# A change to a kernel

A Trainium2 kernel in Tile. Each change is traced through the code before it is run; then its result is given, and at the end why.

## The inputs

From the reference program:

~~~python
D_MODEL = 1024
BATCH = 1
SEQ = 512
DEPTH = 2
N_MIXERS = 2
HEAD_DIM = 64
ATTN_HEADS = D_MODEL // HEAD_DIM
ATTN_WIDTH = ATTN_HEADS * HEAD_DIM
DILATED_GROUPS = ((128, 1), (512, 4), (2048, 16))
N_GROUPS_A = len(DILATED_GROUPS)
ATTN_IN_COLS = 3 * N_GROUPS_A * ATTN_WIDTH + ATTN_WIDTH
REL_BUCKETS = 32
REL_MAX_DIST = 2048
SSM_WIDTH = D_MODEL
SSM_GROUP = 16
SSM_N_GROUPS = SSM_WIDTH // SSM_GROUP
SSM_STATE = 64
N_ATTN_LAYERS = (DEPTH + 1) // 2
N_SSM_LAYERS = DEPTH // 2
EPS = 1e-6
NEG = -1e30
DEPTH_2 = 4
N_MIXERS_2 = 3
N_A = (DEPTH_2 + 2) // N_MIXERS_2
N_B = (DEPTH_2 + 1) // N_MIXERS_2
N_C = DEPTH_2 // N_MIXERS_2
DA_HEADS = 8
DA_HEAD_DIM = 64
DA_QK = 2 * DA_HEADS * DA_HEAD_DIM
DA_V = DA_HEADS * 2 * DA_HEAD_DIM
HG_EXPAND = 128
HG_HEADS = D_MODEL // HG_EXPAND
HG_KDIM = HG_EXPAND
HG_VDIM = D_MODEL // HG_HEADS
HG_FDIM = HG_HEADS * HG_KDIM
HG_CHUNK = 64
SW_Q_HEADS = 16
SW_KV_HEADS = 2
SW_HEAD_DIM = 64
SW_GROUP = SW_Q_HEADS // SW_KV_HEADS
def setup_inputs(seed=0):
    out = dict(first_inputs(seed))
    for name, value in second_inputs(seed + 1).items():
        if name != "x":
            out[name + "_2"] = value
    return out
def setup_inputs(seed=0):
    import zlib
    import numpy as np
    out = dict(_drawn_inputs(seed))
    spreads = {}
    factors = {'ssm_a_re': 8.0,
     'ssm_b_glu': 8.0,
     'hg_lower_bound_2': 8.0,
     'da_subln_2': 8.0,
     'hg_gnorm_2': 8.0,
     'sw_sinks_2': 8.0}
    for name, (base, spread) in spreads.items():
        noise = np.random.default_rng([zlib.crc32(name.encode()), seed]).standard_normal(out[name].shape)
        drawn = base * np.exp(spread * noise) if base else spread * noise
        out[name] = jnp.asarray(drawn.astype(out[name].dtype))
    for name, factor in factors.items():
        out[name] = (out[name] * factor).astype(out[name].dtype)
    return out
~~~

## The kernel

This version passes the check below. Parts that the changes do not touch are left out, as marked.

~~~python
import math
from contextlib import ExitStack
from itertools import chain
import numpy as np
import concourse.bass as bass
import concourse.tile as tile
from concourse import mybir
from concourse._compat import with_exitstack
F32 = mybir.dt.float32
F32R = mybir.dt.float32r
ACTF = mybir.ActivationFunctionType
ALU = mybir.AluOpType
AX = mybir.AxisListType
P = 128
S = 512
D = 1024
TB = S // P
KT = D // P
ALPHA = 8.0 ** 0.25
BIG = 1e30
def run(steps):
    for _ in steps:
        pass
def together(active, n):
    for _ in range(n):
        for g in list(active):
            if next(g, active) is active:
                active.remove(g)
        yield
def weave(main, fill, n, of, after=0):
    i = j = 0
    for _ in main:
        i += 1
        while j < n and j * of < (i - after) * n:
            j += 1
            next(fill, None)
class Core:
    def __init__(self, ctx, tc):
        self.tc = tc
        nc = self.nc = tc.nc
        def pool(name, bufs, **k):
            return ctx.enter_context(tc.tile_pool(name=name, bufs=bufs, **k))
        PS = bass.MemoryType.PSUM
        self.const = pool("const", 1)
        self.wraw = pool("wraw", 2)
        self.whi = pool("whi", 3)
        self.wlo = pool("wlo", 3)
        self.t2p = pool("t2p", 8)
        self.gp = pool("gp", 16)
        self.pp = None
        self.sm = pool("sm", 4)
        self.dram = pool("dram", 1, space=bass.MemoryType.DRAM)
        self.ps_mm = pool("ps_mm", 3, space=PS)
        self.ps_sc = pool("ps_sc", 2, space=PS)
        self.ps_tr = pool("ps_tr", 2, space=PS)
        self.ps_av = pool("ps_av", 1, space=PS)
        self.n = 0
        ones = self.const.tile([P, P], F32, name="ones")
        self.ident = self.const.tile([P, P], F32, name="ident")
        nc.gpsimd.memset(ones, 1.0)
        nc.gpsimd.affine_select(out=self.ident, in_=ones, pattern=[[-1, P]], compare_op=ALU.is_equal,
                                fill=0.0, base=0, channel_multiplier=1)
        self.mhalf = self.const.tile([P, 4], F32, name="mhalf")
        nc.gpsimd.memset(self.mhalf, -0.5)
        self.xh = self.const.tile([P, KT, S], F32R, name="xh")
        self.xl = self.const.tile([P, KT, S], F32R, name="xl")
# ... lines 67 to 72 stand in the diff
    def close_tables(self):
        while self.bg is not None:
            self.tick()
        self.side.close()
        self.pp = self.side.enter_context(self.tc.tile_pool(name="pp", bufs=6, side="right"))
    def tb1(self, shape, name, bufs=1, tag=None):
        return self.tb.tile(shape, F32, tag=tag or name, name=self.nm(name), bufs=bufs)
    def tick(self):
        self.ticks += 1
        if self.bg is None or self.ticks <= 1:
            return
        if next(self.bg, True):
            self.bg = None
    def nm(self, s):
        self.n += 1
        return f"{s}_{self.n}"
    def g(self, shape, dt=F32, name="g", pool=None):
        return (pool or self.gp).tile(shape, dt, tag="g", name=self.nm(name))
    def t2(self, shape, dt=F32, name="t"):
        return self.t2p.tile(shape, dt, tag="t2", name=self.nm(name))
    def small(self, shape, name, bufs=None):
        return self.sm.tile(shape, F32, tag=name, name=self.nm(name), bufs=bufs)
    def psum(self, shape, pool, name="ps"):
        return pool.tile(shape, F32, tag="ps", name=self.nm(name))
    def bcast(self, vec, name="bc"):
        t = self.g([P, vec.shape[0]], name=name, pool=self.pp)
        self.nc.sync.dma_start(out=t, in_=vec.partition_broadcast(P))
        return t
    def split(self, src, hi, lo):
# ... lines 102 to 107 stand in the diff
            n = w.shape[1]
            self.nc.sync.dma_start(out=raw[:, :, c:c + n], in_=w.rearrange("(k p) c -> p k c", p=P))
            c += n
        hi = self.whi.tile([P, kt, cols], F32R, tag="w", name=self.nm("wh"))
        lo = self.wlo.tile([P, kt, cols], F32R, tag="w", name=self.nm("wl"))
        self.split(raw, hi, lo)
        return hi, lo
    def mm3(self, ps, a, b, start, stop):
        nc = self.nc
        nc.tensor.matmul(ps, lhsT=a[0], rhs=b[0], start=start, stop=False)
        nc.tensor.matmul(ps, lhsT=a[0], rhs=b[1], start=False, stop=False)
        nc.tensor.matmul(ps, lhsT=a[1], rhs=b[0], start=False, stop=stop)
    def xT(self, k, sl):
        return self.xh[:, k, sl], self.xl[:, k, sl]
    def projF(self, *a, **k):
        run(self.projF_steps(*a, **k))
    def projF_steps(self, pieces, cols, epi, X=None):
        X = X or self.xT
        wh, wl = self.chunk(pieces, KT, cols)
        for m in range(cols // P):
            ps = self.psum([P, S], self.ps_mm, "mm")
            ms = slice(m * P, m * P + P)
            for k in range(KT):
                self.mm3(ps, (wh[:, k, ms], wl[:, k, ms]), X(k, slice(0, S)), k == 0, k == KT - 1)
                if k == KT // 2 - 1:
                    yield
            epi(m, ps)
            yield
    def projF_halves(self, *a, **k):
        run(self.projF_halves_steps(*a, **k))
    def projF_halves_steps(self, ws, epis):
        ch = [self.chunk(w if isinstance(w, list) else [w], KT, 256) for w in ws]
        pss = [[self.psum([P, S], pool, "mm") for m in range(2)] for pool in (self.ps_sc, self.ps_mm)]
        for hf in range(2):
            ts = slice(hf * 256, hf * 256 + 256)
            for c in range(2):
                for m in range(2):
                    ms = slice(m * P, m * P + P)
                    for k in range(KT):
                        self.mm3(pss[c][m][:, ts], (ch[c][0][:, k, ms], ch[c][1][:, k, ms]), self.xT(k, ts),
                                 k == 0, k == KT - 1)
                    if hf == 1:
                        epis[c](m, pss[c][m])
                    yield
    def projT(self, *a):
        run(self.projT_steps(*a))
    def projT_steps(self, w, epi):
        toks = [slice(i * P, i * P + P) for i in range(TB)]
        wh, wl = self.chunk([w], KT, 256)
        for tp in range(2):
            ps = self.psum([P, 2, 256], self.ps_mm, "mm")
            for j in range(2):
                for k in range(KT):
                    self.mm3(ps[:, j, :], self.xT(k, toks[2 * tp + j]), (wh[:, k, :], wl[:, k, :]),
                             k == 0, k == KT - 1)
                if j == 0:
                    yield
            epi(tp, ps)
            yield
    def down(self, *a, **k):
        run(self.down_steps(*a, **k))
    def down_steps(self, X, w, epi):
        ch = [self.chunk([w[:, n * 512:n * 512 + 512]], 4, 512) for n in range(2)]
        for tb in range(TB):
            for n in range(2):
                ps = self.psum([P, 512], self.ps_mm, "mm")
                for k in range(4):
                    self.mm3(ps, X(k, slice(tb * P, tb * P + P)), (ch[n][0][:, k, :], ch[n][1][:, k, :]),
                             k == 0, k == 3)
                epi(tb, n, ps)
                yield
# ... lines 179 to 191 left out
    def sigmoid(self, out, x):
        A = self.nc.scalar.activation
        A(out=out, in_=x, func=ACTF.Exp, scale=-1.0)
        A(out=out, in_=out, func=ACTF.Ln, bias=1.0)
# ... lines 196 to 204 left out
    def moments(self, x):
        st = self.small([P, 2, 6], "bnst")
        mv = self.small([P, 2], "bnmv")
        for c in range(2):
            self.nc.vector.bn_stats(out=st[:, c, :], in_=x[:, c * 512:(c + 1) * 512])
        self.nc.vector.bn_aggr(out=mv, in_=st)
# ... lines 211 to 214 left out
    def rms_rstd(self, x, ms=None):
        if ms is None:
# ... lines 217 to 231 left out
    def residual(self, tb, n, ps, first):
        sl = slice(n * 512, n * 512 + 512)
        h = self.h[tb]
        if first:
# ... lines 236 to 239 left out
    def out_proj(self, G, w, ln_g, ln_b):
        yield from self.down_steps(G, w[0:512], lambda tb, n, ps: self.residual(tb, n, ps, True))
        gb, bb = self.bcast(ln_g, "lng"), self.bcast(ln_b, "lnb")
        def epi(tb, n, ps):
# ... lines 244 to 247 left out
        yield from self.down_steps(lambda k, ts: G(4 + k, ts), w[512:], epi)
    def ffn(self, w_up, w_down, ln_g, ln_b, p, w_ple):
        nc = self.nc
        us = {}
        def up(st):
            us[st] = []
            def epi(m, ps):
                if m == 0:
                    us[st].append((self.g([P, 2, S], F32R, "uh"), self.g([P, 2, S], F32R, "ul")))
# ... lines 257 to 260 left out
                self.split(u, us[st][-1][0][:, m, :], us[st][-1][1][:, m, :])
            ws = [w_up[:, st * 512 + c * 256:st * 512 + c * 256 + 256] for c in range(2)]
            if st == 0:
                self.projF_halves(ws, [epi, epi])
            else:
                for w in ws:
                    self.projF([w], 256, epi)
        def down(st, done=None):
            def epi(tb, n, ps):
                self.residual(tb, n, ps, st == 0)
                if done and n == 1:
                    done(tb)
            self.down(lambda k, ts: (us[st][k // 2][0][:, k % 2, ts], us[st][k // 2][1][:, k % 2, ts]),
                      w_down[st * 512:st * 512 + 512], epi)
            del us[st]
        up(0)
        for st in range(1, 8):
            up(st)
            down(st - 1)
        pp = self.ple_prepare(p)
# ... lines 281 to 300 left out
    def ple_product(self, ph, pl, w_ple):
        wh, wl = self.chunk([w_ple], 2, 1024)
        e = [self.g([P, D], name="ple") for _ in range(TB)]
        for tb in range(TB):
            ts = slice(tb * P, tb * P + P)
            for n in range(2):
                ns = slice(n * 512, n * 512 + 512)
                ps = self.psum([P, 512], self.ps_sc, "mm")
                for k in range(2):
                    self.mm3(ps, (ph[:, k, ts], pl[:, k, ts]), (wh[:, k, ns], wl[:, k, ns]), k == 0, k == 1)
                self.nc.scalar.copy(e[tb][:, ns], ps)
        return e
    def ple(self, e, w_gate, last, out=None):
        nc = self.nc
        for c in range(4):
            cs = slice(c * 256, c * 256 + 256)
            def epi(tp, ps):
# ... lines 318 to 327 left out
            self.projT(w_gate[:, cs], epi)
    def bias_operands(self, rel_bias, onehot, L):
# ... lines 330 to 332 left out
        nc.scalar.dma_start(out=rb[0:32, :], in_=rel_bias)
# ... lines 334 to 353 left out
    def pair_scores(self, products, bias, lo, nm, l, seed):
        nc = self.nc
        ps = self.psum([P, 2, 256], self.ps_sc, "sc")
        s = self.t2([P, 2, 256], name="s")
        for e in range(2):
            products(e, ps[:, e, :])
            nc.vector.tensor_tensor_reduce(out=s[:, e, lo:], in0=ps[:, e, :256 - lo], in1=bias[:, e, lo:], scale=1.0,
                                           scalar=seed[:, e:e + 1] if seed is not None else 3e38,
                                           op0=ALU.add, op1=ALU.min, accum_out=nm[:, e:e + 1])
            nc.scalar.activation(out=s[:, e, lo:], in_=s[:, e, lo:], func=ACTF.Exp, scale=-1.0,
                                 bias=nm[:, e:e + 1], accum_out=l[:, e:e + 1])
        return s
    def pair_turn(self, s, lo, copy):
        ps = self.psum([P, 2, 2, P], self.ps_tr, "tr")
# ... lines 368 to 386 left out
    def dilated(self, w_in, d1, g_out, rest):
        nc = self.nc
        def col(which, g, q):
            c0 = which * 3072 + g * 1024 + q * 256
            return w_in[:, c0:c0 + 256]
# ... lines 392 to 396 left out
        def project_v(qd, g, t):
            t["v", g] = V = self.g([P, TB, 256], name="v")
            if g == 0:
                yield from self.projT_steps(col(2, 0, qd),
                                            lambda tp, ps: nc.scalar.copy(V[:, 2 * tp:2 * tp + 2, :], ps))
                return
            def epi(m, ps):
# ... lines 404 to 411 left out
            yield from self.projF_steps([col(2, g, qd)], 256, epi)
        def with_late(steps):
            while True:
                n = len(late)
                if next(steps, steps) is steps:
# ... lines 417 to 421 left out
        def project_q(qd, g, t):
# ... lines 423 to 426 left out
            def epi(m, ps):
# ... lines 428 to 430 left out
            yield from self.projF_steps([col(0, g, qd)], 256, epi)
        def project_k(qd, g, t):
            t["k", g] = K = self.g([P, 2, S], name="k")
            yield from self.projF_steps([col(1, g, qd)], 256,
                                        lambda m, ps: nc.vector.tensor_copy(dst(K, m, g), view(ps, g)))
        def project_z(qd, t):
            t["z"] = zs = self.g([P, 2, S], name="zs")
            yield from self.projF_steps([w_in[:, 9216 + qd * 256:9472 + qd * 256]], 256,
                                        lambda m, ps: self.silu(zs[:, m, :], ps))
        def bias(qd, t):
            t["b0"] = self.g([P, 4, 256], name="b0")
            self.bias_tile(t["b0"], d1, 4 * qd, 4, 127, 256)
        def attend(qd, g, t):
            st = t["st", g] = self.small([P, TB, 2, 4], f"st{g}", 2)
# ... lines 445 to 449 left out
            def scores(i):
                u, m = divmod(i, 2)
                us, hs = slice(u * P, u * P + P), slice(2 * m, 2 * m + 2)
                def products(e, ps):
                    if g == 0:
                        k0 = max(0, u - 1) * P
                        nc.tensor.matmul(ps[:, :u * P + P - k0], lhsT=t["q", 0][m][:, e, us],
                                         rhs=t["k", 0][:, m, k0:u * P + P], start=True, stop=True)
                        return
                    for i in range(2):
                        nc.tensor.matmul(ps[:, i * P:i * P + P], lhsT=t["q", 1 + i][m][:, e, us],
                                         rhs=t["k", 1 + i][:, m, us], start=True, stop=True)
                return self.pair_scores(products, b[:, hs, :], lo(i), st[:, u, 0, hs], st[:, u, 1, hs], None)
# ... lines 463 to 480 left out
        def merge(qd, t):
            st0, st1, O0, O1, zs = t["st", 0], t["st", 1], t["O", 0], t["O", 1], t["z"]
# ... lines 483 to 486 left out
            for i, (st, other, O) in enumerate(sides):
# ... lines 488 to 498 left out
            for x8, (st, other, O) in zip(x8s, sides):
# ... lines 500 to 504 left out
                nc.vector.tensor_tensor(out=mn, in0=st[:, :, 0, :], in1=po[:, :, 0, :], op=ALU.min)
                nc.vector.tensor_tensor(out=e[:, 0], in0=mn, in1=st[:, :, 0, :], op=ALU.subtract)
                nc.vector.tensor_tensor(out=e[:, 1], in0=mn, in1=po[:, :, 0, :], op=ALU.subtract)
                nc.scalar.activation(out=e, in_=e, func=ACTF.Exp)
                den = self.small([P, TB, 4], "den", 2)
                nc.vector.tensor_tensor(out=den, in0=e[:, 1], in1=po[:, :, 1, :], op=ALU.mult)
                nc.vector.tensor_tensor(out=mn, in0=e[:, 0], in1=st[:, :, 1, :], op=ALU.mult)
                nc.vector.tensor_tensor(out=den, in0=den, in1=mn, op=ALU.add)
                nc.vector.reciprocal(out=den, in_=den)
                nc.vector.tensor_tensor(out=den, in0=den, in1=e[:, 0], op=ALU.mult)
                Ov = O.rearrange("p u (h d) -> p (u h) d", d=64)
                nc.vector.tensor_tensor(out=Ov, in0=Ov,
                                        in1=den.rearrange("p u (h o) -> p (u h) o", o=1).to_broadcast([P, 16, 64]),
                                        op=ALU.mult)
            yield
            for m in range(2):
                ms = slice(m * P, m * P + P)
                p0 = self.psum([P, TB, P], self.ps_tr, "tr")
                p1 = self.psum([P, TB, P], self.ps_tr, "tr")
                for u in range(TB):
                    self.trans(p0[:, u, :], O0[:, u, ms])
                for u in range(TB):
                    self.trans(p1[:, u, :], O1[:, u, ms])
                t = self.t2([P, S])
                nc.scalar.copy(t, p0.rearrange("p u t -> p (u t)"))
                tv = t.rearrange("p (j r) -> p r j", r=4)
                nc.vector.tensor_tensor(out=tv, in0=tv, in1=p1, op=ALU.add)
                nc.vector.tensor_tensor(out=t, in0=t, in1=zs[:, m, :], op=ALU.mult)
                self.split(t, hi[:, m, :], lo[:, m, :])
                yield
        now = {}
        bias(0, now)
        for f in (project_v, project_q, project_k):
            run(f(0, 0, now))
        for qd in range(4):
            nxt = {}
            fill = with_late(chain(*(f(qd, g, now) for g in (1, 2) for f in (project_v, project_q, project_k))))
            weave(attend(qd, 0, now), fill, 24, 9)
            run(fill)
            for n in "qkv":
                del now[n, 0]
            if qd < 3:
                fill = chain(project_z(qd, now), project_v(qd + 1, 0, nxt), project_q(qd + 1, 0, nxt))
                weave(attend(qd, 1, now), fill, 12, 10)
                run(fill)
                bias(qd + 1, nxt)
                fill = project_k(qd + 1, 0, nxt)
                weave(merge(qd, now), fill, 4, 4)
                run(fill)
                now = nxt
        self.close_tables()
# ... lines 556 to 562 stand in the diff
        for tb in range(TB):
            rs = self.rms_rstd(self.h[tb])
            nc.vector.scalar_tensor_tensor(out=self.h[tb], in0=self.h[tb], scalar=rs, in1=gb,
                                           op0=ALU.mult, op1=ALU.mult)
# ... lines 567 to 573 stand in the diff
        self.h = [self.g([P, D], name="h", pool=pool) for _ in range(TB)]
        for tb in range(TB):
            queue.dma_start(out=self.h[tb], in_=x[tb * P:tb * P + P])
# ... lines 577 to 583 stand in the diff
        for st in range(2):
            if st == 1:
                gb = self.bcast(post_g)
                nb = self.bcast(next_g) if next_g is not None else None
                self.load_h(x, nc.gpsimd, pool=self.pp if nb is None else None)
            def epi(tb, n, ps):
                sl = slice(n * 512, n * 512 + 512)
                if st == 0:
                    nc.scalar.copy(y[tb][:, sl], ps)
                    return
                nc.vector.tensor_tensor(out=y[tb][:, sl], in0=y[tb][:, sl], in1=ps, op=ALU.add)
                if n == 0:
                    ms[tb] = self.small([P, 2], "ms")
                self.mean_sq(y[tb][:, sl], ms[tb][:, n:n + 1])
                if n == 0:
                    return
                rs = self.rms_rstd(y[tb], ms[tb])
                h = self.h[tb]
                nc.vector.scalar_tensor_tensor(out=y[tb], in0=y[tb], scalar=rs, in1=gb, op0=ALU.mult, op1=ALU.mult)
                nc.vector.tensor_tensor(out=h, in0=h, in1=y[tb], op=ALU.add)
                if nb is None:
                    self.to_x(h, tb)
                    return
                if spill is not None:
                    nc.gpsimd.dma_start(out=spill[tb * P:tb * P + P], in_=h)
# ... lines 609 to 615 stand in the diff
        nc.gpsimd.dma_start(out=lt, in_=lam.partition_broadcast(P))
        lam2 = self.small([P, 2], "lam2", 1)
        junk = self.t2([P, 2, 64], name="lj")
        for i in range(2):
            nc.vector.tensor_tensor_reduce(out=junk[:, i, :], in0=lt[:, 2 * i, :], in1=lt[:, 2 * i + 1, :], scale=1.0,
                                           scalar=0.0, op0=ALU.mult, op1=ALU.add, accum_out=lam2[:, i:i + 1])
        nc.scalar.activation(out=lam2, in_=lam2, func=ACTF.Exp)
        nlam = self.small([P, 1], "nlam", 1)
        nc.vector.tensor_tensor(out=nlam, in0=lam2[:, 1:2], in1=lam2[:, 0:1], op=ALU.subtract)
        nc.vector.tensor_scalar(out=nlam, in0=nlam, scalar1=-lam_init, scalar2=None, op0=ALU.add)
        sub = self.small([P, 128], "sub", 1)
        nc.gpsimd.dma_start(out=sub, in_=subln.partition_broadcast(P))
        nc.vector.tensor_scalar(out=sub, in0=sub, scalar1=1.0 - lam_init, scalar2=None, op0=ALU.mult)
        def project(qd, out):
            cs = lambda i, n: w_in[:, i * 1024 + qd * 256 + n.start:i * 1024 + qd * 256 + n.stop]
            V = self.g([P, TB, 256], name="v")
            yield from self.projT_steps(cs(2, slice(0, 256)),
                                        lambda tp, ps: nc.scalar.copy(V[:, 2 * tp:2 * tp + 2, :], ps))
            for m in range(2):
                bt = self.g([P, 2, S], name="bt")
                self.bias_tile(bt, d2, 4 * qd + 2 * m, 2, 127, S)
                q, kh, kl = (self.g([P, 2, S], F32R, n) for n in ("q", "kh", "kl"))
                epi = lambda i, ps: (self.pack_k(ps, kh, kl) if i else self.pack_q(ps, q))
                ms = slice(m * P, m * P + P)
                yield from self.projF_steps([cs(0, ms), cs(1, ms)], 256, epi)
                out.append((bt, q, kh, kl, V))
        def scores(bt, Q, Kh, Kl, V, u, m):
            nk = u * P + P
            nm, l = self.small([P, 2], "nm"), self.small([P, 2], "l")
            ss = []
            for e in range(2):
                ps = self.psum([P, S], self.ps_sc, "sc")
                s = self.t2([P, S], name="s")
                self.packed_scores(ps[:, :max(nk, 256)], Q[:, e, u * P:nk], Kh[:, e, :], Kl[:, e, :],
                                   slice(0, max(nk, 256)))
                nc.vector.tensor_tensor_reduce(out=s[:, :nk], in0=ps[:, :nk], in1=bt[:, e, S - nk:], scale=1.0,
                                               scalar=3e38, op0=ALU.add, op1=ALU.min, accum_out=nm[:, e:e + 1])
                nc.scalar.activation(out=s[:, :nk], in_=s[:, :nk], func=ACTF.Exp, scale=-1.0,
                                     bias=nm[:, e:e + 1], accum_out=l[:, e:e + 1])
                ss.append(s)
            r1, f2 = self.small([P, 2], "r1"), self.small([P, 1], "f2")
            nc.vector.reciprocal(out=r1, in_=l)
            nc.vector.tensor_tensor(out=f2, in0=l[:, 0:1], in1=r1[:, 1:2], op=ALU.mult)
            nc.vector.tensor_tensor(out=f2, in0=f2, in1=nlam, op=ALU.mult)
            a = ss[0]
            nc.vector.scalar_tensor_tensor(out=a[:, :nk], in0=ss[1][:, :nk], scalar=f2, in1=a[:, :nk],
                                           op0=ALU.mult, op1=ALU.add)
# ... lines 663 to 680 left out
        def attend(qd, qkv):
            late, ots = {}, {}
            for i in range(8 + 3):
# ... lines 684 to 694 left out
                if i >= 4 and i % 2 == 0:
                    m, w = divmod(i // 2 - 2, 2)
                    ts = slice(256 * w, 256 * w + 256)
                    self.put(ots.pop(i // 2 - 2), *(g[:, m, ts] for g in g_out[qd]))
                yield
        self.heads_by_quarters(project, attend, rest, 14, 11, 0, 1)
    def put(self, ot, hi, lo):
        ps = self.psum([P, 2, P], self.ps_tr, "tr")
# ... lines 703 to 721 left out
        self.nc.tensor.matmul(ps, lhsT=q, rhs=kh[:, ks], start=True, stop=False)
        self.nc.tensor.matmul(ps, lhsT=q, rhs=kl[:, ks], start=False, stop=True)
    def heads_by_quarters(self, project, attend, rest, n, period, tail, after):
        qkv, active = [], []
        run(project(0, qkv))
        for qd in range(4):
            nxt = []
            fill = project(qd + 1, nxt) if qd < 3 else rest
# ... lines 730 to 734 left out
            run(fill)
            qkv = nxt
    def swa(self, w_in, sinks, d2, g_out, rest):
# ... lines 738 to 750 left out
        k0, k1 = w_in[:, 1024:1088], w_in[:, 1088:1152]
        def project(qd, out):
# ... lines 753 to 755 left out
            w, q_epi = [w_in[:, qd * 256:qd * 256 + 256]], lambda m, ps: self.pack_q(ps, Q[m])
            if qd:
                yield from self.projF_steps(w, 256, q_epi)
            else:
                yield from self.projF_halves_steps([[k0, k0, k1, k1], w], [
                    lambda m, ps: self.split(ps, Kh[:, m, :], Kl[:, m, :]), q_epi])
                yield from self.projF_steps([w_in[:, 1152:1280]], 128, v_epi)
            out += b0, Q
        def attend(qd, bq):
# ... lines 765 to 787 left out
            def values(i, pt):
# ... lines 789 to 796 left out
                if m == 1:
                    us = slice(u * P, u * P + P)
                    self.split(po.pop(u), g_out[qd][0][:, :, us], g_out[qd][1][:, :, us])
            return self.attend_pairs(8, scores, lo, values)
        self.heads_by_quarters(project, attend, rest, 20, 10, 0, 0)
    def pairs(self):
        return [(self.g([P, 2, S], F32R, "gh"), self.g([P, 2, S], F32R, "gl")) for _ in range(4)]
    def of_pairs(self, G):
        return lambda k, ts: (G[k // 2][0][:, k % 2, ts], G[k // 2][1][:, k % 2, ts])
# ... lines 806 to 809 left out
        ps = self.psum([P, 4, 8], self.ps_av, "lb")
# ... lines 811 to 814 left out
        mx, sm = t[:, 0, :], t[:, 1, :]
# ... lines 816 to 827 left out
    def hgrn(self, w_in, gnorm, lower, masks, g_out, rest):
# ... lines 829 to 838 left out
        def project(qd, out):
            cs = lambda i: w_in[:, i * 1024 + qd * 256:i * 1024 + qd * 256 + 256]
            q, k, G, V = (self.g([P, 2, S], name=n) for n in "qkGv")
            sg = self.g([P, 2, S], name="sg", pool=self.pp)
            V = V.rearrange("p a (u c) -> p (a u) c", c=256)
            def f_epi(m, ps):
                h = 2 * qd + m
                f = G[:, m, :]
# ... lines 847 to 853 left out
            if qd:
                yield from self.projF_steps([cs(1)], 256, f_epi)
                yield from self.projF_steps([cs(0)], 256, q_epi)
            else:
                yield from self.projF_halves_steps([cs(1), cs(0)], [f_epi, q_epi])
            yield from self.projT_steps(cs(2), lambda tp, ps: nc.scalar.copy(V[:, 2 * tp:2 * tp + 2, :], ps))
            yield from self.projF_steps([cs(3)], 256, lambda m, ps: self.silu(sg[:, m, :], ps))
            out += q, k, G, V, sg
        def attend(qd, t):
            q, k, G, V, sg = t
            heads = [self.hgrn_head(q[:, m, :], k[:, m, :], G[:, m, :], V[:, :, m * P:m * P + P], sg[:, m, :], gn, mk,
                                    g_out[qd][0][:, m, :], g_out[qd][1][:, m, :]) for m in range(2)]
            for i in range(16):
                next(heads[0], None)
                if i >= 6:
                    next(heads[1], None)
                yield
        self.heads_by_quarters(project, attend, rest, 16, 13, 3, 4)
    def hgrn_head(self, q, k, G, V, sg, gn, mk, out_h, out_l):
        nc = self.nc
        A = self.t2([P, TB, P], name="A")
        Gt = G.rearrange("p (u t) -> p u t", t=P)
        cut = lambda a, h: a.rearrange("p (b t) -> p b t", t=2 * h)
        def prepare(i):
            h = 64 >> i
            U = self.t2([P, S], name="U")
            Gv, Uv = cut(G, h), cut(U, h)
# ... lines 881 to 899 left out
        ps = self.psum([P, TB, P], self.ps_sc, "lv")
        for u in range(TB):
            us = slice(u * P, u * P + P)
            nc.tensor.matmul(ps[:, u, :], lhsT=k[:, us], rhs=q[:, us], start=True, stop=True)
        nc.vector.tensor_tensor(out=A, in0=ps, in1=self.ident[:, None, :].to_broadcast([P, TB, P]), op=ALU.mult)
        yield
        for i in range(1, 7):
# ... lines 907 to 923 left out
            if i == 3:
                ps = self.psum([P, 3, P], self.ps_av, "st")
# ... lines 926 to 933 left out
        Q, o, t = G, q, k
        nc.scalar.activation(out=Q, in_=G, func=ACTF.Exp)
# ... lines 936 to 952 left out
        ps = self.psum([P, TB, P], self.ps_tr, "tr")
# ... lines 954 to 970 left out
    def s5_tables(self, T, a_re, a_im, log_dt, b_re, b_im, c_re, c_im, d_skip):
        nc = self.nc
        V = nc.vector
        NG, NA, W = 64, 9, 7
        T.update({n: self.dram.tile(s, F32, name="s5" + n) for n, s in (
            ("mi", [8, P, 8, P]), ("mo", [8, P, 8, P]), ("w", [8, P, 8, P]), ("ct", [8, P, S]), ("st", [8, P, S]))})
        def sc(name, n=NG):
            return self.tb1([P, n], name)
        are, aim, dt, x = sc("are"), sc("aim"), sc("dt"), sc("ax")
# ... lines 980 to 1134 left out
        def rotations(ft, hf):
            ws = slice(8 * ft + 4 * hf, 8 * ft + 4 * hf + 4)
            ct, st, t = (self.tb1([P, 4, 64], "w", W) for _ in range(3))
            V.memset(ct[:, :, 0:1], 1.0)
            V.memset(st[:, :, 0:1], 0.0)
            for j in range(6):
                n = 1 << j
                ab = [v[:, 3 + j, ws].rearrange("p (g o) -> p g o", o=1).to_broadcast([P, 4, n]) for v in (AC, AS)]
                self.cmul(ct[:, :, n:2 * n], st[:, :, n:2 * n], ct[:, :, 0:n], st[:, :, 0:n], ab[0], ab[1],
                          t[:, :, 0:n])
            V.tensor_scalar(out=st, in0=st, scalar1=nsgn, scalar2=None, op0=ALU.mult)
            for n, v in (("ct", ct), ("st", st)):
                nc.sync.dma_start(out=T[n][ft][:, 256 * hf:256 * hf + 256], in_=v.rearrange("p g k -> p (g k)"))
        loaded = load(0)
        yield
        for ft in range(8):
            cg, cw, bb, bbs, bx = prepare(ft, *loaded)
            if ft < 7:
                loaded = load(ft + 1)
            cks = []
            for hf in range(4):
                ck, bt = pair(ft, hf, cg, cw, bb, bbs)
                cks.append(ck)
                yield
                turned(ft, hf, bt)
                if hf % 2:
                    within(ft, hf // 2, bx, cks[-2:])
            rotations(ft, 0)
            rotations(ft, 1)
            yield
    def s5(self, w_in, w_glu, b_glu, T):
        nc = self.nc
        V = nc.vector
        bg = self.small([P, 8], "bg", 1)
        nc.gpsimd.dma_start(out=bg, in_=b_glu.rearrange("(f p) -> p f", p=P))
        ud = self.dram.tile([8, P, 8, 64], F32, name="s5u")
        yd = self.dram.tile([8, P, 8, 64], F32, name="s5y")
        G, zs, par_a, par_b, uf, yts = {}, {}, {}, {}, {}, {}
        fl = lambda t: t.rearrange("p g k -> p (g k)")
        by_chunk = lambda d: d.rearrange("(g c) s k -> (c s) g k", c=16)
        def load_a(ft):
            mi, cs = self.g([P, 8, P], name="mi"), self.g([P, 2, 8, 64], name="cs")
            nc.sync.dma_start(out=mi, in_=T["mi"][ft])
            for i, n in enumerate(("ct", "st")):
                nc.sync.dma_start(out=fl(cs[:, i]), in_=T[n][ft])
            par_a[ft] = mi, cs[:, 0], cs[:, 1]
        def load_b(ft):
            w, mo = (self.g([P, 8, P], name=n, pool=self.pp) for n in ("w", "mo"))
            nc.sync.dma_start(out=w, in_=T["w"][ft])
            nc.sync.dma_start(out=mo, in_=T["mo"][ft])
            par_b[ft] = w, mo
        def turn_w(ft):
            w, mo = par_b[ft]
            wt = self.g([P, 8, 16, 8], name="wt", pool=self.pp)
            nc.gpsimd.tensor_copy(wt.rearrange("p g c s -> p g s c"), w.rearrange("p g (s c) -> p g s c", c=16))
            par_b[ft] = wt.rearrange("p g c s -> p g (c s)"), mo
# ... lines 1191 to 1197 stand in the diff
            nc.scalar.copy(out[0:64], in_[64:128])
            nc.scalar.copy(out[64:128], in_[0:64])
        def states(ft):
            mi, ct, st = par_a.pop(ft)
            u, f = uf[ft][:, 0], uf[ft][:, 1]
            rt = self.t2([P, 8, 64], name="rt")
            nc.gpsimd.tensor_copy(rt, T["r8"][:, 8 * ft:8 * ft + 8].rearrange("p (g o) -> p g o", o=1)
                                  .to_broadcast([P, 8, 64]))
            nc.gpsimd.memset(rt[:, :, 0:1], 0.0)
            pf = self.psum([P, 8, 64], self.ps_sc, "f")
            for g in range(8):
                nc.tensor.matmul(pf[:, g, :], lhsT=mi[:, g, :], rhs=u[:, g, :], start=True, stop=True)
            fs = self.t2([P, 8, 64], name="fs")
            swapped(fs, pf)
            V.tensor_tensor(out=f, in0=pf, in1=ct, op=ALU.mult)
            V.tensor_tensor(out=fs, in0=fs, in1=st, op=ALU.mult)
            V.tensor_tensor(out=f, in0=f, in1=fs, op=ALU.add)
            V.tensor_tensor_scan(out=fl(f), data0=fl(rt), data1=fl(f), initial=0.0, op0=ALU.mult, op1=ALU.add)
            fs = self.t2([P, 8, 64], name="fs")
            swapped(fs, f)
            V.tensor_tensor(out=f, in0=f, in1=ct, op=ALU.mult)
            V.tensor_tensor(out=fs, in0=fs, in1=st, op=ALU.mult)
            V.tensor_tensor(out=f, in0=f, in1=fs, op=ALU.subtract)
        def outputs(ft):
            w, mo = par_b.pop(ft)
            t = uf.pop(ft)
            py = self.psum([P, 8, 64], self.ps_sc, "y")
            for g in range(8):
                nc.tensor.matmul(py[:, g, :], lhsT=w[:, g, :], rhs=t[:, 0, g, :], start=True, stop=False)
# ... lines 1227 to 1235 stand in the diff
            yt = fl(yts.pop(ft))
            nc.scalar.activation(out=yt, in_=yt, func=ACTF.Gelu_apprx_tanh)
            self.split(yt, *(t[:, ft % 2, :] for t in G[ft // 2]))
        def gate(z, ps):
            if z % 2 == 0:
                zs[z // 2] = self.g([P, 2, S], name="zs")
# ... lines 1242 to 1250 stand in the diff
                    if slots[ft] == n:
                        f(ft)
        def slot(n, ps):
            if tiles[n] < 8:
                store_u(tiles[n], ps)
# ... lines 1256 to 1264 stand in the diff
            sg = self.t2([P, S], name="sg")
            nc.scalar.activation(out=sg, in_=ps, func=ACTF.Sigmoid, bias=bg[:, ft:ft + 1])
            y = self.t2([P, S], name="y")
            gh, gl = (t[:, ft % 2, :].bitcast(F32) for t in G[ft // 2])
            V.tensor_tensor(out=y, in0=gh, in1=gl, op=ALU.add)
            V.tensor_tensor(out=y, in0=y, in1=sg, op=ALU.mult)
            V.tensor_tensor(out=sg.rearrange("p (k s) -> p s k", s=8), in0=y.rearrange("p (s k) -> p s k", k=64),
                            in1=zs[ft // 2][:, ft % 2, :].rearrange("p (s k) -> p s k", k=64), op=ALU.mult)
            self.split(sg, self.xh[:, ft, :], self.xl[:, ft, :])
        for c in range(4):
            self.projF([w_glu[:, c * 256:c * 256 + 256]], 256, lambda m, ps: glu(2 * c + m, ps), X=self.of_pairs(G))
def level_masks():
    out = np.zeros((128, 7, 64), np.float32)
    for i in range(7):
        h = 64 >> i
        for s in range(128):
            if s % (2 * h) < h:
                b = s // (2 * h)
                out[s, i, b * h:b * h + h] = 1
    return out
def buckets(dist, max_dist):
    n = np.maximum(dist, 1).astype(np.float32)
    large = 16 + (np.log(n / np.float32(16)) / np.float32(math.log(max_dist / 16)) * np.float32(16)).astype(np.int32)
    return np.where(dist < 16, np.maximum(dist, 0), np.minimum(large, 31))
def onehot(dist, valid, max_dist):
    o = np.zeros((33, len(dist)), np.float32)
    b = buckets(dist, max_dist)
    for i in range(len(dist)):
        if valid[i]:
            o[b[i], i] = -1.0
        else:
            o[32, i] = BIG
    return o
def constants():
    i = np.arange(384)
    j = 127 - np.arange(256)
    oh1 = np.concatenate([
        onehot(255 - i, (i >= 127) & (i <= 255), 2048),
        onehot(4 * j, j >= 0, 2048),
        onehot(4 * j, (j >= 0) & (j % 4 == 0), 2048)], axis=1)
    r = 511 - np.arange(640)
    w = 255 - i
    oh2 = np.concatenate([onehot(r, r >= 0, 128), onehot(w, (w >= 0) & (w < 128), 128)], axis=1)
    return {"oh1": oh1, "oh2": oh2, "lmask": level_masks()}
@with_exitstack
def blocks(ctx: ExitStack, tc: tile.TileContext, a: dict, out: bass.AP):
    c = Core(ctx, tc)
    c.exp_ln_tables()
    c.open_tables()
    ctx.callback(lambda: c.side.close())
    T = {}
    c.bg = c.s5_tables(T, *[a["ssm_" + n][0] for n in (
# ... lines 1317 to 1323 stand in the diff
    for i in range(4):
        G = c.pairs()
        j = i // 3
        kind = ("da", "hg", "sw")[i % 3]
        rest = c.out_proj(c.of_pairs(G), a[f"{kind}_w_out_2"][j], a["ln_g_2"][i, 0], a["ln_b_2"][i, 0])
        if i % 3 == 0:
            c.diff_attention(a["da_w_in_2"][j], a["da_lambda_2"][j], a["da_subln_2"][j], d2,
                             0.8 - 0.6 * math.exp(-0.3 * i), G, rest)
        elif i % 3 == 1:
            c.hgrn(a["hg_w_in_2"][j], a["hg_gnorm_2"][j], a["hg_lower_bound_2"], a["lmask"], G, rest)
        else:
            c.swa(a["sw_w_in_2"][j], a["sw_sinks_2"][j], d2, G, rest)
        run(rest)
        e = c.ffn(a["w_up_2"][i], a["w_down_2"][i], a["ln_g_2"][i, 1], a["ln_b_2"][i, 1],
                  a["p_2"][i, 0], a["w_ple_2"][i])
        c.ple(e, a["w_ple_gate_2"][i], i == 3, out[0])
_INS = ["x", "rel_bias", "attn_pre_norm", "attn_w_in", "attn_w_out", "attn_post_norm", "ssm_pre_norm", "ssm_w_in",
        "ssm_a_re", "ssm_a_im", "ssm_log_dt", "ssm_b_re", "ssm_b_im", "ssm_c_re", "ssm_c_im", "ssm_d", "ssm_w_glu",
        "ssm_b_glu", "ssm_w_out", "ssm_post_norm", "p_2", "rel_bias_2", "hg_lower_bound_2", "da_w_in_2",
        "da_lambda_2", "da_subln_2", "da_w_out_2", "hg_w_in_2", "hg_gnorm_2", "hg_w_out_2", "sw_w_in_2",
        "sw_sinks_2", "sw_w_out_2", "ln_g_2", "ln_b_2", "w_up_2", "w_down_2", "w_ple_2", "w_ple_gate_2"]
def kernel(**inputs):
    import concourse.bacc as _bacc
    from concourse.bass_utils import run_bass_kernel_spmd as _run
    nc = _bacc.Bacc("TRN2", target_bir_lowering=False, num_devices=1)
    arrays, aps = {}, {}
    for name, a in [(n, inputs[n]) for n in _INS] + list(constants().items()):
        a = np.ascontiguousarray(a)
        arrays[f"in_{name}_dram"] = a
        aps[name] = nc.dram_tensor(f"in_{name}_dram", a.shape, mybir.dt.from_np(a.dtype), kind="ExternalInput").ap()
    out = nc.dram_tensor("out_0_dram", (1, S, D), F32, kind="ExternalOutput").ap()
    with tile.TileContext(nc) as tc:
        blocks(tc, aps, out)
    r = _run(nc, [arrays], core_ids=[0])
    return r.results[0]["out_0_dram"]
~~~

## The check

Each version is built for the chip and then run in the instruction-level simulator with its race detector on. The run must end, and the outputs must be finite and agree with the reference within bounds. A version can fail by a data race, a semaphore race, a deadlock, NaN or inf, wrong values, a read of memory that it has not written, or a refusal by the build. The simulator fills memory that was never written with NaN and refuses most reads of bytes that still belong to an earlier tile. Tile gives a tile its slot at its first write; tiles of one tag take their slots in the order in which the code first writes them, while other ready work may be reordered; a deadlock over slots is found when the kernel is built.

## Change 1, to the kernel above

~~~diff
--- before.py
+++ after.py
@@ -67,6 +67,7 @@
         self.h = None
         self.bg = None
         self.ticks = 0
+        self.ahead = None
     def open_tables(self):
         self.side = ExitStack()
         self.tb = self.side.enter_context(self.tc.tile_pool(name="tb", bufs=1, side="right"))
@@ -102,6 +103,9 @@
         self.nc.scalar.copy(hi, src)
         self.nc.vector.tensor_tensor(out=lo, in0=src, in1=hi.bitcast(F32), op=ALU.subtract)
     def chunk(self, pieces, kt, cols):
+        if self.ahead is not None:
+            ready, self.ahead = self.ahead, None
+            return ready
         raw = self.wraw.tile([P, kt, cols], F32, tag="w", name=self.nm("wr"))
         c = 0
         for w in pieces:
@@ -556,7 +560,7 @@
         fill = chain(project_z(3, now), rest)
         weave(attend(3, 1, now), fill, 8, 10)
         weave(merge(3, now), fill, 4, 4)
-    def mixer_a(self, x, pre_g, post_g, w_in, w_out, bias, next_g, spill=None):
+    def mixer_a(self, x, pre_g, post_g, w_in, w_out, bias, next_g, spill=None, next_w=None):
         nc = self.nc
         bias = self.bias_operands(*bias)
         gb = self.load_h(x, nc.sync, pre_g)
@@ -567,7 +571,8 @@
             self.to_x(self.h[tb], tb)
         d1 = self.bias_vectors(*bias)
         G = []
-        rest = self.out_proj_rms(lambda k, ts: self.of_pairs(G)(k, ts), w_out, post_g, x, next_g, spill)
+        rest = self.out_proj_rms(lambda k, ts: self.of_pairs(G)(k, ts), w_out, post_g, x, next_g, spill,
+                                 next_w)
         self.dilated(w_in, d1, G, rest)
         run(rest)
     def load_h(self, x, queue, gain=None, pool=None):
@@ -577,7 +582,7 @@
             if tb == 0 and gain is not None:
                 gain = self.bcast(gain)
         return gain
-    def out_proj_rms(self, G, w, post_g, x, next_g, spill=None):
+    def out_proj_rms(self, G, w, post_g, x, next_g, spill=None, next_w=None):
         nc = self.nc
         y = [self.g([P, D], name="y", pool=self.pp if spill is not None else None) for _ in range(TB)]
         ms = {}
@@ -609,7 +614,12 @@
                 rs = self.rms_rstd(h)
                 nc.vector.scalar_tensor_tensor(out=y[tb], in0=h, scalar=rs, in1=nb, op0=ALU.mult, op1=ALU.mult)
                 self.to_x(y[tb], tb)
-            yield from self.down_steps(lambda k, ts: G(4 * st + k, ts), w[st * 512:st * 512 + 512], epi)
+            steps = self.down_steps(lambda k, ts: G(4 * st + k, ts), w[st * 512:st * 512 + 512], epi)
+            if st == 1 and next_w is not None:
+                next(steps)
+                self.ahead = self.chunk([next_w], KT, 256)
+                yield
+            yield from steps
     def diff_attention(self, w_in, lam, subln, d2, lam_init, g_out, rest):
         nc = self.nc
         lt = self.t2([P, 4, 64], name="lam")
@@ -1191,7 +1201,7 @@
         def store_u(ft, ps):
             us = self.t2([P, 8, 64], name="us")
             nc.scalar.copy(us[:, ::-1, :], ps.rearrange("p (k s) -> p s k", s=8))
-            nc.gpsimd.dma_start(out=ud[ft], in_=us)
+            nc.scalar.dma_start(out=ud[ft], in_=us)
             uf[ft] = t = self.g([P, 2, 8, 64], name="uf")
             nc.gpsimd.dma_start(out=t[:, 0], in_=by_chunk(ud[ft]))
         def swapped(out, in_):
@@ -1227,9 +1237,9 @@
                 nc.tensor.matmul(py[:, g, 1:64], lhsT=mo[:, g, :], rhs=t[:, 1, g, 0:63], start=False, stop=True)
             ys = self.t2([P, 8, 64], name="ys")
             nc.scalar.copy(ys, py)
-            nc.gpsimd.dma_start(out=by_chunk(yd[ft]), in_=ys)
+            nc.scalar.dma_start(out=by_chunk(yd[ft]), in_=ys)
             yts[ft] = yt = self.t2([P, 8, 64], name="yt")
-            nc.gpsimd.dma_start(out=yt, in_=yd[ft])
+            nc.sync.dma_start(out=yt, in_=yd[ft])
         def gelu(ft):
             if ft % 2 == 0:
                 G[ft // 2] = self.g([P, 2, S], F32R, "gh"), self.g([P, 2, S], F32R, "gl")
@@ -1242,9 +1252,9 @@
             nc.scalar.activation(out=zs[z // 2][:, z % 2, :].rearrange("p (s k) -> p s k", k=64),
                                  in_=ps.rearrange("p (k s) -> p s k", s=8), func=ACTF.Silu)
         tiles = 0, 1, 8, 9, 2, 3, 4, 5, 6, 7, 10, 11, 12, 13, 14, 15
-        stages = ((states, (3, 4, 6, 7, 8, 9, 10, 12)), (outputs, (5, 6, 8, 9, 10, 11, 12, 14)),
-                  (gelu, (8, 8, 11, 11, 13, 13, 15, 15)), (turn_w, (4, 5, 7, 8, 9, 10, 11, 13)),
-                  (load_a, (-1, -1, -1, 3, 4, 6, 7, 8)), (load_b, (2, 3, 5, 6, 8, 9, 10, 11)))
+        stages = ((states, (4, 5, 6, 7, 8, 9, 10, 11)), (outputs, (6, 7, 8, 9, 10, 11, 12, 13)),
+                  (gelu, (9, 9, 11, 11, 13, 13, 15, 15)), (turn_w, (5, 6, 7, 8, 9, 10, 11, 12)),
+                  (load_a, (-1, -1, -1, 4, 5, 6, 7, 8)), (load_b, (2, 3, 4, 7, 8, 9, 10, 11)))
         def stage_work(n):
             for f, slots in stages:
                 for ft in range(8):
@@ -1256,9 +1266,11 @@
             else:
                 gate(tiles[n] - 8, ps)
             stage_work(n)
+        wc = [w_in[:, c * P:c * P + 256] for c in tiles[::2]]
+        first = self.projF_halves_steps(wc[:2], [lambda m, ps: slot(m, ps), lambda m, ps: slot(2 + m, ps)])
+        next(first)
         stage_work(-1)
-        wc = [w_in[:, c * P:c * P + 256] for c in tiles[::2]]
-        self.projF_halves(wc[:2], [lambda m, ps: slot(m, ps), lambda m, ps: slot(2 + m, ps)])
+        run(first)
         for c in range(2, 8):
             self.projF([wc[c]], 256, lambda m, ps: slot(2 * c + m, ps))
         def glu(ft, ps):
@@ -1317,7 +1329,7 @@
         "a_re", "a_im", "log_dt", "b_re", "b_im", "c_re", "c_im", "d")])
     x1 = c.dram.tile([S, D], F32, name="x1")
     c.mixer_a(a["x"][0], a["attn_pre_norm"][0], a["attn_post_norm"][0], a["attn_w_in"][0], a["attn_w_out"][0],
-              (a["rel_bias"], a["oh1"], 896), a["ssm_pre_norm"][0], x1)
+              (a["rel_bias"], a["oh1"], 896), a["ssm_pre_norm"][0], x1, a["ssm_w_in"][0][:, 0:256])
     c.s5(a["ssm_w_in"][0], a["ssm_w_glu"][0], a["ssm_b_glu"][0], T)
     d2 = c.bias_vectors(*c.bias_operands(a["rel_bias_2"], a["oh2"], 1024))
     run(c.out_proj_rms(c.xT, a["ssm_w_out"][0], a["ssm_post_norm"][0], x1, None))
~~~

### Trace

1. The diff, hunk by hunk.
 - `Core.__init__`: new field `self.ahead = None`.
 - `chunk`: if `self.ahead` is set, it is returned once and cleared. Pools `wraw` (2), `whi` (3), `wlo` (3), tag "w".
 - `mixer_a`: new parameter `next_w`, passed to `out_proj_rms`.
 - `out_proj_rms`: at `st == 1`, one step of `down_steps`, then `self.ahead = self.chunk([next_w], KT, 256)`, an extra `yield`, then the remaining steps.
 - `store_u`: the store to `ud[ft]` moves from gpsimd to scalar.
 - `outputs`: the store to `yd` moves to scalar, the load of `yt` to sync.
 - `stages`: new slot numbers for `states`, `outputs`, `gelu`, `turn_w`, `load_a`, `load_b`; pools `gp` (16), `pp` (6), `t2p` (8) and `ps_sc` (2).
 - `s5` head: the first step of `projF_halves_steps` runs before `stage_work(-1)`.
 - `blocks`: `a["ssm_w_in"][0][:, 0:256]` is passed as `next_w`.

2. Does the right caller consume `ahead`? `down_steps` builds both of its chunks in its first line, before its first `yield`, so `next(steps)` has already taken them. The prefetch runs with `ahead` None, so it builds real tiles. The remaining `down_steps` trips call no `chunk`, and the printed part of `epi` calls none. In `dilated`, the last fill takes 8 + 4 = 12 steps: 4 of `project_z`, 8 of `st == 0`. So `st == 1` starts in `run(rest)`, and no other projection is interleaved with it. The next `chunk` call is in `s5` for `wc[0]`. With `tiles[::2]` = 0, 8, 2, 4, 6, 10, 12, 14, `wc[0]` is `w_in[:, 0:256]`, exactly `next_w`. The shape [P, 8, 256] matches. Content is right.

3. Do the weight slots hold? While `st == 1` runs, `ch` holds 2 of the 3 `whi` and `wlo` slots, and the prefetch takes the third. [P, 4, 512] and [P, 8, 256] are both 8 KiB. In `s5`, `wc[1]` needs a slot freed by `st == 1`, whose matmuls are all earlier in code order. A raw tile is released by its own split. This closes.

4. Does the early `next(first)` cause trouble? It allocates two `ps_sc` and two `ps_mm` tiles in Python, and issues the matmuls of `hf = 0, c = 0, m = 0`, which read `xh` and `xl` after `run(rest)` has emitted their writes. `stage_work(-1)` then emits only `load_a(0..2)`, with no PSUM. The first `ps_sc` tile beyond these comes from `states(0)` at n = 4, after both `pss[0]` tiles were read by `slot(0)` and `slot(1)`. No bank cycle there.

5. Are the moved DMAs legal and ordered? All three are plain float32 copies, so the SP or ACT queue can issue them. The Trainium skill's page on DMA says two DMAs are not ordered by sharing a queue, and a reader must wait for the writer's completion semaphore. `ud` and `yd` are tiles of the `dram` pool, so Tile tracks the write followed by the read and inserts that wait. The queue change removes no hand-written wait.

6. Do the new slot numbers keep producer before consumer? Tiles by n: u0, u1, z0, z1, u2, u3, u4, u5, u6, u7, z2 and onward.
 - `states(2)` at 6 follows `uf[2]` at 4; `states(7)` at 11 follows `uf[7]` at 9.
 - `load_a(3)` at 4 precedes `states(3)` at 7; `load_a(7)` at 8 precedes 11.
 - `load_b(3)` at 7 precedes `turn_w(3)` at 8 and `outputs(3)` at 9.
 - `gelu(7)` at 15 follows `outputs(7)` at 13.
 The dictionaries are all filled in time.

7. Does `gp` (16) hold? After n = -1: 6. With uf0, uf1 and zs: 9. At n = 4: plus uf2, minus two in `states(0)`, plus two in `load_a(3)`: 10. At n = 5: 11. From n = 6 to 8 it peaks at about 12. At n = 9: uf7 makes 12, then -2 and -1, then `gh`, `gl` make 11. This fits in 16.

8. Does `pp` hold? It is opened by `bufs=6`. Every tile from `self.g(..., pool=self.pp)` has tag "g", one slot each. The four `y` and two `bcast` tiles of `mixer_a` have their last reads before `s5`, so `pp` can drain. By hand with the new numbers:
 - n = 2: `load_b(0)` writes w0, mo0. Live 2.
 - n = 3: `load_b(1)` writes w1, mo1. Live 4.
 - n = 4: `load_b(2)` writes w2, mo2. Live 6, since `load_b` now has `(2, 3, 4, ...)`. No `turn_w` or `outputs` is at n ≤ 4.
 - n = 5: `turn_w(0)` asks for `wt = self.g([P, 8, 16, 8], name="wt", pool=self.pp)`. This is the seventh tile.

9. Can any of the six be released before wt0 is first written?
 - w0: its reader is the copy `nc.gpsimd.tensor_copy(wt..., w...)`, the very instruction that needs the slot.
 - mo0: read in `outputs(0)` at n = 6, in the matmul group that starts from `lhsT=w[:, g, :]`, where `w` is the view of wt0.
 - w1 and w2: read by `turn_w(1)` at 6 and `turn_w(2)` at 7, which first-write wt1 and wt2. Those come after wt0 in the tag's order.
 - mo1 and mo2: read in `outputs(1)` and `outputs(2)`, which need wt1 and wt2.
 All six wait on wt0, and wt0 waits on one of them. First writes of one tag follow code order, so w2 and mo2 cannot be held back behind wt0 to break the circle.

10. Cross-check with the old numbers, since the count must fit the passing code. `load_b` at 2, 3, 5, 6 and `turn_w` at 4, 5, 7, 8, with `outputs` at 5, 6, 8. At n = 4: 4 live plus wt0 = 5, then w0 leaves, 4. At n = 5, `outputs(0)` comes first in `stages` and frees wt0 and mo0: 2. `turn_w(1)` makes 3, then 2; `load_b(2)` makes 4. At n = 6 `outputs(1)` leaves 2 and `load_b(3)` makes 4. At n = 7 `turn_w(2)` peaks at 5. The old peak is 5 of 6; the new one is 7 of 6, so the counting method agrees with the passing version.

11. Remaining pool, `t2p` (8): at n = 9, yt0 to yt3 may be live, with short-lived `us`, `rt`, `fs`, `ys` used in turn. The live count stays under 8.

12. Weighing. The weight prefetch, the early matmuls and the DMA queue moves close. The fault is the slot table: moving `load_b(2)` to 4 and `turn_w(0)` to 5 puts three w/mo pairs in `pp` before the first `wt`. The cycle does not depend on timing, and slot allocation is settled while the kernel is built, so it precedes any numerical result. The forecast is a deadlock over the `pp` slots, found by the build, at wt0.

Verdict before the run: it deadlocks (chance of passing: 3 in 100).

### Result

The version deadlocked.

~~~text
DeadlockException: Deadlock detected!
Tile sub_3977_25097 (needed by I-25098, InstDMACopy from kernel.py::637) is waiting for a slot of tag 'sub' of pool 'sm' (bufs=1); all of that tag's slots are held by sub_1505_8959.
Tile wt_1268_7554 (needed by I-7555, InstTensorCopy from kernel.py::1199) is waiting for a slot of tag 'g' of pool 'pp' (bufs=6); all of that tag's slots are held by mo_1244_7397, mo_1246_7426, mo_1260_7496, w_1243_7396, w_1245_7425, w_1259_7495.
Tile mm_1338_7930 (needed by I-7931, InstMatmult from kernel.py::121) is waiting for a slot of tag 'ps' of pool 'ps_mm' (bufs=3); all of that tag's slots are held by mm_1287_7651, mm_1305_7745, mm_1320_7833.
Tile wh_1387_8279 (needed by I-8281, InstTensorCopy from kernel.py::103) is waiting for a slot of tag 'w' of pool 'whi' (bufs=3); all of that tag's slots are held by wh_1336_7926, wh_1364_8099, wh_1379_8212.
Tile wr_1404_8421 (needed by I-8422, InstDMACopy from kernel.py::113) is waiting for a slot of tag 'w' of pool 'wraw' (bufs=2); all of that tag's slots are held by wr_1386_8277, wr_1395_8349.
If the tiles on a line above must be live at the same time, raise bufs= for their tag or give some of them another tag.
  line 1367, in kernel: with tile.TileContext(nc) as tc:
~~~

## Trying a fix

Steps 8 and 9 found this. The second line names wt_1268 as the seventh tile of pp; its six holders are the w and mo tiles of load_b(0), load_b(1) and load_b(2). The repair must put the third pair's first write behind turn_w(0).

~~~diff
--- before.py
+++ after.py
@@ -1255,5 +1255,5 @@
         stages = ((states, (4, 5, 6, 7, 8, 9, 10, 11)), (outputs, (6, 7, 8, 9, 10, 11, 12, 13)),
                   (gelu, (9, 9, 11, 11, 13, 13, 15, 15)), (turn_w, (5, 6, 7, 8, 9, 10, 11, 12)),
-                  (load_a, (-1, -1, -1, 4, 5, 6, 7, 8)), (load_b, (2, 3, 4, 7, 8, 9, 10, 11)))
+                  (load_a, (-1, -1, -1, 4, 5, 6, 7, 8)), (load_b, (2, 3, 5, 7, 8, 9, 10, 11)))
         def stage_work(n):
             for f, slots in stages:
~~~

Slot 5 runs turn_w before load_b, so wt0 is the fifth tile; w0 then leaves, and w2 and mo2 make six of six. At 6, outputs(0) frees two before wt1; at 7, two tiles remain after outputs(1), wt2 replaces w2, and load_b(3) makes four. Later slots repeat that. The other message lines look like work stalled behind wt0. The risk is a second fault hidden by the full pool; gp peaks at 12 of 16. Chance of passing: 88 in 100.

The patched version passed the check.

The pass confirms that the cycle over `pp` is gone and nothing hidden behind it failed; the patched version was not run on a chip. The patch cures the fault for the check, giving up one slot of load-ahead for `load_b(2)` and leaving `pp` full at n = 5. "The repair must put the third pair's first write behind turn_w(0)" is too strong: `bufs=7` would also hold wt0, if space allows.

## Why change 1 failed

Tile gives a slot at a tile's first write, and first writes of one tag follow code order; the check states both. A stage that copies into a new tile of its input's tag needs a free slot before its input can leave. Before the change, `load_b(2)` stood at 5, behind `turn_w(0)` at 4 and `outputs(0)` at 5, so two pairs at most were loaded when a `wt` was first written.

On a chip. The build stops while the instructions are being ordered, so no program exists and nothing reaches a chip.

The trace in hindsight. The forecast of a deadlock was right, and steps 8 and 9 decided it. Step 10, recounted, gives the old table a peak of 5, and the `gp` count of step 7 peaks at 12. Step 5 rested on Tile's tracking of the DRAM tiles `ud` and `yd`; the patched version keeps those queue moves, the prefetch and the early `next(first)`, so its pass bears them out together in the simulator, though no run tested one of them alone. The trace named no second fault, and the run of the patched version showed none.

To carry over. When a table of pipeline slots is moved, recount the live tiles of each pool tag in code order at every slot, honouring the order of stages within a slot. Check that a stage whose output tile shares its input's tag still finds a free slot before its input can be released.
